# A change to a kernel

A Trainium2 kernel in raw Bass. Each change is traced through the code before it is run; then its result is given, and at the end why.

## The inputs

From the reference program:

~~~python
D_MODEL = 1024
BATCH = 1
SEQ = 256
DEPTH = 2
CHUNK = 64
Q_BLOCK = 128
N_A_LAYERS = DEPTH // 2
N_B_LAYERS = DEPTH - N_A_LAYERS
RWKV_HEAD = 64
RWKV_HEADS = D_MODEL // RWKV_HEAD
DECAY_LORA = 64
ICLR_LORA = 64
GATE_LORA = 160
LNX_EPS = 64e-5
MLA_HEADS = 16
QK_NOPE = 64
QK_ROPE = 32
V_HEAD = 64
Q_LORA = 384
KV_LORA = 256
ROPE_THETA = 10000.0
NEG_INF = -1e30
D_FF = 2816
CONV_W = 3
NORM_EPS = 1e-6
ROPE_THETA_2 = 500000.0
ROPE_FRACTION = 4
N_MIXERS = 2
DIFF_HEAD_DIM = 64
DIFF_HEADS = D_MODEL // (2 * DIFF_HEAD_DIM)
DIFF_V_DIM = 2 * DIFF_HEAD_DIM
DSA_HEAD_DIM = 64
DSA_HEADS = D_MODEL // DSA_HEAD_DIM
DSA_Q_RANK = D_MODEL // 4
IDX_HEADS = 8
IDX_DIM = 64
TOPK_MAX = 256
D_FF_2 = 4 * D_MODEL
N_DIFF_LAYERS = (DEPTH + 1) // 2
N_DSA_LAYERS = DEPTH // 2
_drawn_inputs = setup_inputs
def setup_inputs(seed=0):
    out = dict(first_inputs(seed))
    for name, value in second_inputs(seed + 1).items():
        if name != "x":
            out[name + "_2"] = value
    return out
def setup_inputs(seed=0):
    import zlib
    import numpy as np
    out = dict(_drawn_inputs(seed))
    spreads = {}
    factors = {'ffn_conv_b': 4.873,
     'a_w1': 6.473,
     'a_w2': 6.807,
     'norm_mix_2': 4.338,
     'norm_mlp_2': 3.507,
     'diff_q_norm_2': 8.0,
     'diff_k_norm_2': 8.0,
     'diff_lam_q1_2': 4.913,
     'diff_lam_k1_2': 8.0,
     'diff_subln_2': 5.899,
     'dsa_cq_norm_2': 7.153,
     'dsa_q_norm_2': 8.0,
     'dsa_k_norm_2': 8.0}
    for name, (base, spread) in spreads.items():
        noise = np.random.default_rng([zlib.crc32(name.encode()), seed]).standard_normal(out[name].shape)
        drawn = base * np.exp(spread * noise) if base else spread * noise
        out[name] = __import__('jax').numpy.asarray(drawn.astype(out[name].dtype))
    for name, factor in factors.items():
        out[name] = (out[name] * factor).astype(out[name].dtype)
    return out
~~~

## The kernel

This version passes the check below. Parts that the changes do not touch are left out, as marked.

~~~python
from contextlib import ExitStack
import math
import numpy as np
import concourse.bass as bass
from concourse import mybir
F32 = mybir.dt.float32
F32R = mybir.dt.float32r
I32 = mybir.dt.int32
ALU = mybir.AluOpType
ACT = mybir.ActivationFunctionType
AX_X = mybir.AxisListType.X
P = 128
# ... lines 13 to 15 left out
KT = D // P
DFF = 2816
DFF2 = 4096
H = 16
# ... lines 20 to 49 left out
    at, out = 0, {}
# ... lines 51 to 54 left out
def program(nc, d, out_d):
    COL, NCOL = offsets(COLS)
    ROW, NROW = offsets(ROWS)
    CON, NCON = offsets(CONSTS)
    ctx = ExitStack()
    with ctx:
# ... lines 61 to 66 left out
        def over(name, base, at, shape, dt=F32R):
            return nc.alloc_sbuf_tensor_at(name, shape, dt, offset=place[base] + 4 * at)
        def sem(name):
            return ctx.enter_context(nc.semaphore(name))
        ps = ctx.enter_context(nc.psum_tensor("ps", [P, 8, 512], F32))
        ringA = sb("ringA", [P, 2, 4096])
        ringB = sb("ringB", [P, 2, 4096])
# ... lines 74 to 77 left out
        rows = sb("rows", [P, NROW])
# ... lines 79 to 99 left out
        def row(name):
            a, n = ROW[name]
            return rows[:, a:a + n]
# ... lines 103 to 116 left out
        con_in = sem("con_in")
        const_in = sem("const_in")
        x_in = sem("x_in")
        a_loaded = [sem("a_loaded0"), sem("a_loaded1")]
        b_loaded = [sem("b_loaded0"), sem("b_loaded1")]
        a_used = sem("a_used")
        ah_rdy = sem("ah_rdy")
        al_rdy = sem("al_rdy")
        bh_rdy = sem("bh_rdy")
        bl_rdy = sem("bl_rdy")
        b_used = sem("b_used")
        ht_rdy = sem("ht_rdy")
        out_done = sem("out_done")
        dve_c = sem("dve_c")
        act_c = sem("act_c")
        ss_rdy = sem("ss_rdy")
        sd_rdy = sem("sd_rdy")
        rms_rdy = sem("rms_rdy")
        xn_rdy = sem("xn_rdy")
        tp_rdy = sem("tp_rdy")
        hv_rdy = sem("hv_rdy")
        ha_rdy = sem("ha_rdy")
        job_rdy = sem("job_rdy")
        job_out = sem("job_out")
        m_rdy = sem("m_rdy")
        msd_rdy = sem("msd_rdy")
        x_done = sem("x_done")
        f1_rdy = sem("f1_rdy")
        gc_rdy = sem("gc_rdy")
        ge_rdy = sem("ge_rdy")
        h_rdy = sem("h_rdy")
        xs_rdy = sem("xs_rdy")
        wk = {n: sem("wk_" + n) for n in
              ["ang", "cs",
               "sq", "rkp",
               "lc", "kkn",
               "exp",
               "ops", "clr",
# ... lines 155 to 160 stand in the diff
               ["tsm", "src",
                "src2", "osd",
                "osq",
                "sc", "s", "e",
                "p",
                "pt", "pte",
                "o", "ov",
                "ix", "ixr", "ixs"]}
        def kview(name, w):
            return d[name].rearrange("(k p) n -> p k n", p=P)
        def std(name, n0, n):
            v = kview(name, n)
            return [(0, 4, n, v[:, 0:4, n0:n0 + n]), (4 * n, 4, n, v[:, 4:8, n0:n0 + n])]
        A = []
        a_at = {}
        def add(name, loads):
            a_at.setdefault(name, len(A))
            A.append(loads)
        add("lora", std("w_lora", 0, 2 * LORA + GLORA))
        for w in ("w_k", "w_r", "w_v"):
            for c in range(2):
                add(w, std(w, c * 512, 512))
        for c in range(2):
            add("wo0", std("a_w_o", c * 512, 512))
        a_at["ffn0"] = len(A)
        A += [None] * 11
# ... lines 187 to 196 left out
        a_at["ffn1"] = len(A)
# ... lines 198 to 202 left out
        a_at["mlp0"] = len(A)
# ... lines 204 to 213 left out
        G0 = {"ffn0": 0, "ffn1": 11, "mlp0": 22, "mlp1": 30}
        NCH = {"ffn0": 11, "ffn1": 11, "mlp0": 8, "mlp1": 8}
        def chunk_walk(eng, name, step):
# ... lines 217 to 219 left out
            pairs = (n - 3) // 2
            with eng.Fori(0, pairs) as i:
                step(i * 2 + 2, 0)
                step(i * 2 + 3, 1)
            for c in range(2 + 2 * pairs, n):
                step(c, c % 2)
        JOBS = [("lora", 2), ("k", 4), ("wz", 4), ("az", 4), ("r", 4), ("kk", 4), ("v", 2),
                ("bonus", 1), ("v2", 2), ("bk", 4), ("kvd", 2), ("qd", 2), ("ckv", 1), ("kvu", 8), ("cq", 2), ("qu", 8),
                ("qk1", 16), ("din", 12), ("qk2", 8), ("sin", 10), ("scq", 1), ("uq", 6), ("ixt", 3),
                ("qk3", 8)]
        J, NJ = offsets(JOBS)
# ... lines 231 to 239 left out
        MI = {n: i for i, n in enumerate(["o0", "ffn0", "o1", "ffn1", "o2", "mlp0", "o3", "mlp1"])}
# ... lines 241 to 243 left out
        INST = ["ffn0", "ffn1", "mlp0", "mlp1"]
# ... lines 245 to 262 left out
        for w, n in [("wo0", 2), ("ffn0", 11), ("wo1", 2), ("ffn1", 11), ("din", 6), ("wo2", 2),
                     ("mlp0", 8), ("sin", 5), ("wo3", 2), ("mlp1", 8)]:
            for c in range(n):
# ... lines 266 to 277 left out
                else:
                    a_free.append((m_rdy, 2 * (MI["o" + w[2]] + 1)))
# ... lines 280 to 313 left out
        R = [ringB[:, i // 2, 2048 * (i % 2):2048 * (i % 2) + 2048] for i in range(4)]
# ... lines 315 to 331 left out
            lane.update(M=lane["N2T"], MT=lane["N4T"], M2=lane["N2"], M2T=lane["N4"], M4T=lane["N8"])
            for i, r in enumerate(["R", "u0", "u1"]):
                lane[r] = lo2[:, n * 768 + i * 256:n * 768 + i * 256 + 256]
            lanes.append(lane)
        ht = xnflat[:, 0:512]
        gc = xnflat[:, 512:1024].rearrange("p (g n) -> p g n", g=2)
        ge = xnflat[:, 1024:1536].rearrange("p (g n) -> p g n", g=2)
        rl = xnflat[:, 512:1536].rearrange("p (g n) -> p g n", g=2)
        c = Carve()
        m_down = c(576).rearrange("p (t n) -> p t n", t=2)
        m_ckvn = c(512).rearrange("p (t n) -> p t n", t=2)
        m_ckvT = c(512).rearrange("p (k n) -> p k n", k=2)
        m_qd = c(768).rearrange("p (t n) -> p t n", t=2)
        m_cqn = c(768).rearrange("p (t n) -> p t n", t=2)
        m_cqT = c(768).rearrange("p (k n) -> p k n", k=3)
        m_k = c(3072).rearrange("p (t h n) -> p t h n", t=2, h=H)
        m_q = c(3072).rearrange("p (t h n) -> p t h n", t=2, h=H)
        m_rt = c(1024)
        m_KT = ringB[:, 0, :].rearrange("p (h t) -> p h t", h=H)
        m_QT = ringB[:, 1, :].rearrange("p (h t) -> p h t", h=H)
        hT2 = m_QT.rearrange("p h t -> p (h t)")[:, 0:2048].rearrange("p (k t) -> p k t", k=KT)
        m_v = rows[:, ROW["lnx_w"][0]:ROW["lnx_w"][0] + 2048].rearrange("p (t n) -> p t n", t=2)
        m_soft = c(3456)
        c = Carve(8192)
        d_p = c(6144).rearrange("p (j t n) -> p j t n", j=3, t=2)
        d_soft = c(3456)
# ... lines 358 to 365 stand in the diff
        s_cqn = c(512).rearrange("p (t n) -> p t n", t=2)
        s_cqT = c(512).rearrange("p (k n) -> p k n", k=2)
        s_ki = c(256).rearrange("p (t j n) -> p t j n", t=2, j=2)
        s_KIT = c(256)
        s_rt = c(512)
        s_rtp = d_rt[:, 0:512]
        s_acc = c(384)
        s_w = c(384)
        s_sel = c(384)
        assert c.at <= 16384
        c.at = 16384
        s_soft = c(3456)
        s_ixr = c(768).rearrange("p (j n) -> p j n", j=2)
# ... lines 379 to 394 stand in the diff
            return ap.unsqueeze(axis).to_broadcast(shape)
        STEPS = [("sb", "v"), ("sk", "v"), ("sn", "v"), ("N2", "a"), ("N2T", "a"), ("E2", "v"),
                 ("N4", "a"), ("N4T", "a"), ("E3", "v"), ("N8", "a"), ("E4", "v"), ("M", "a"),
                 ("MT", "v"), ("M2", "a"), ("M2T", "a"), ("M4T", "v"), ("rhs", "a"), ("y0", "a"),
                 ("y1", "v"), ("y2", "v"), ("U", "v"), ("Y", "a"), ("S", "v")]
        BANKS = {"sb": (0, 1), "sk": (2, 3), "sn": (0, 1), "N2": (2,), "N2T": (3,), "E2": (0,),
                 "N4": (1,), "N4T": (2,), "E3": (3,), "N8": (0,), "E4": (1,), "M": (2,), "MT": (3,),
                 "M2": (0,), "M2T": (1,), "M4T": (2,), "rhs": (3, 0), "y0": (1,), "y1": (2,),
                 "y2": (3,), "U": (0,), "Y": (1, 2), "S": (3,)}
        ORDER = [(u, name, e) for pair in range(4) for name, e in STEPS
                 for u in (2 * pair, 2 * pair + 1) if name != "S" or u < 4]
        PE_N = {(u, name): n + 1 for n, (u, name, _) in enumerate(ORDER)}
        EV_N = {}
        for e in "va":
            for n, (u, name, _) in enumerate([o for o in ORDER if o[2] == e]):
                EV_N[u, name] = (wk["cpv"] if e == "v" else wk["cpa"], n + 1)
        def heads_of(u):
            g = u % 4
            return u // 4, [(0, 2 * g, 0), (1, 2 * g + 1, 0), (2, 2 * g, 64), (3, 2 * g + 1, 64)]
        def lane_bank(u, name, i=0):
            return 4 * (u % 2) + BANKS[name][i]
        block = ctx.enter_context(nc.Block())
        @block.sync
        def _(sp):
            sp.dma_start(x[:, :, :], d["x"].rearrange("(t p) n -> p t n", p=P)).then_inc(x_in, 16)
            sp.dma_start(con[:, :], d["con"]).then_inc(con_in, 16)
            sp.dma_start(cols[:, :], d["cols"]).then_inc(con_in, 16)
            def load_a(i):
# ... lines 423 to 425 left out
                for off, k, n, src in A[i]:
                    dst = ringA[:, i % 2, off:off + k * n].rearrange("p (k n) -> p k n", k=k)
                    sp.dma_start(dst, src).then_inc(a_loaded[i % 2], 16)
            def ffn_loads(w, gate_up):
                n = INST.index(w)
                a0, g0 = a_at[w], G0[w]
                def load_a(ch, par=None):
# ... lines 433 to 439 left out
                    dst = ringA[:, ap, :].rearrange("p (k j n) -> p k j n", k=KT, j=2)
                    if gate_up:
                        wi = d["ffn_w_in%d" % n].rearrange("(k p) m -> p k m", p=P)
                        for j in range(2):
                            sp.dma_start(dst[:, :, j, :], wi[:, :, bass.ds(ch * 256 + j * DFF, 256)]
                                         ).then_inc(a_loaded[ap], 16)
                    else:
                        wi = d["mlp_w1_%d" % (n - 2)].rearrange("(k p) m -> p k m", p=P)
                        dst = ringA[:, ap, :].rearrange("p (k n) -> p k n", k=KT)
                        for j in range(2):
                            sp.dma_start(dst[:, 4 * j:4 * j + 4, :],
                                         wi[:, 4 * j:4 * j + 4, bass.ds(ch * 512, 512)]
                                         ).then_inc(a_loaded[ap], 16)
                def step(ch, par):
                    bp = (g0 + par) % 2
                    if isinstance(ch, int) and ch < 2:
                        if ch == 0:
                            load_a(0)
                            load_a(1)
                            sp.wait_ge(m_rdy, 2 * MI[w])
# ... lines 460 to 466 left out
                    dst = ringB[:, bp, 0:2048 * kk_].rearrange("p (j k n) -> p j k n", j=2, k=kk_)
                    for j in range(2):
                        src = wo[bass.ds((ch * 2 + j) * kk_ * P, kk_ * P), :].rearrange(
                            "(k p) m -> p k m", p=P)
                        sp.dma_start(dst[:, j], src).then_inc(b_loaded[bp], 16)
# ... lines 472 to 474 left out
            for dst, src in [(w2_sb, d["a_w2"]), (a2_sb, d["a_a2"]), (g2a_sb, d["a_g2"][0:P, :]),
                             (g2b_sb, d["a_g2"][P:GLORA, :]), (posi[:, :], d["positions"]),
                             (masks[:, :, :], d["masks"].rearrange("p (m t) -> p m t", m=len(MASKS))),
                             (rows[:, :], d["rows"].to_broadcast([P, NROW]))]:
                sp.dma_start(dst, src).then_inc(const_in, 16)
# ... lines 480 to 482 left out
            for i in range(a_at["kvd"], a_at["ffn1"]):
                load_a(i)
            ffn_loads("ffn1", True)
            for i in range(a_at["din"], a_at["mlp0"]):
                load_a(i)
            ffn_loads("mlp0", False)
# ... lines 489 to 491 left out
            for t in range(NT):
                sp.wait_ge(x_done, 14 + t + 1)
# ... lines 494 to 497 left out
        def _(pe):
# ... lines 499 to 501 left out
            def turn16(name):
                if name in ("o1", "o3"):
                    pe.wait_ge(pre["ov"], {"o1": 16, "o3": 40}[name])
                for t in range(NT):
                    if name in XN:
                        pe.wait_ge(xn_rdy, 2 * XN[name] + t + 1)
                    for k in range(KT):
                        o = (k % 2) * T + t * P
                        dst = ps[:, tbank(name, k // 2), o:o + P]
                        if name in NI:
                            last = mm(dst, x[:, t, k * P:(k + 1) * P], diag[:, t, :],
                                      start=True, stop=True)
                        else:
                            last = nc.tensor.transpose(dst, xn[:, t, k * P:(k + 1) * P], ident)
# ... lines 516 to 571 left out
            def out_proj(n):
                a = a_at["wo%d" % n]
                mi = MI["o%d" % n]
                if mi:
                    pe.wait_ge(x_done, 2 * mi)
# ... lines 577 to 580 left out
            def ffn(w, nf):
# ... lines 582 to 608 left out
                def second(ch, half, first_one=False, last_one=False):
                    pe.wait_ge(bl_rdy, ch * 2 + (2 * g0 + half + 1))
                    pe.wait_ge(h_rdy, ch * 2 + (2 * g0 + half + 1))
                    if first_one and MI[w]:
                        pe.wait_ge(x_done, 2 * MI[w])
# ... lines 614 to 627 left out
                n_in = {"ffn0": "nf0", "ffn1": "nf1", "mlp0": "nm0", "mlp1": "nm1"}[w]
# ... lines 629 to 704 left out
            for t in range(NT):
                for k in range(KT):
                    last = mm(ps[:, b, t * H + 2 * k:t * H + 2 * k + 2],
# ... lines 708 to 841 left out
            def attend(layer, qt, kt, v, dv, softs):
                _, pr, pT = soft(softs)
                diff = layer == 1
                per = 2 if diff else 1
                u0, h0 = 16 * layer, [0, 16, 24][layer]
                def scores(u):
                    if u0 + u >= 4:
                        pe.wait_ge(pre["s"], u0 + u - 3)
                    b = 2 + (u0 + u) % 4
                    q, k = qt(u), kt(u)
                    mm(ps[:, b, 0:P], q[:, 0:P], k[:, 0:P], start=True, stop=True)
                    mm(ps[:, b, P:3 * P], q[:, P:T], k[:, :], start=True, stop=True
                       ).then_inc(pre["sc"], 1)
                def turn(h):
                    if diff:
                        pe.wait_ge(pre["p"], h + 1)
                    else:
                        pe.wait_ge(pre["e"], u0 + h + 1)
                    if h0 + h >= 2:
                        pe.wait_ge(pre["pte"], h0 + h - 1)
                    b = 6 + (h0 + h) % 2
                    for i in range(3):
                        last = nc.tensor.transpose(ps[:, b, i * P:(i + 1) * P],
                                                   pr[:, (per * h) % 4, i * P:(i + 1) * P], ident)
                    last.then_inc(pre["pt"], 1)
                def out(h):
                    pe.wait_ge(pre["pte"], h0 + h + 1)
                    if h0 + h >= 2:
                        pe.wait_ge(pre["ov"], h0 + h - 1)
                    b = (h0 + h) % 2
                    w = pT[:, (h0 + h) % 2, :]
                    mm(ps[:, b, 0:dv], w[:, 0:P], v(0, h), start=True, stop=True)
                    mm(ps[:, b, dv:2 * dv], w[:, P:2 * P], v(0, h), start=True, stop=False)
                    mm(ps[:, b, dv:2 * dv], w[:, 2 * P:3 * P], v(1, h), start=False, stop=True
                       ).then_inc(pre["o"], 1)
                heads = 16 // per
                for u in range(3 * per):
                    scores(u)
                for h in range(heads):
                    turn(h)
                    if h:
                        out(h - 1)
                    for u in range(per * (h + 3), min(per * (h + 4), 16)):
                        scores(u)
                out(heads - 1)
# ... lines 887 to 889 left out
            token_jobs(a_at["qd"], J["qd"][0], hT, KT, [Q_LORA])
            small_turn(J["ckv"][0], m_ckvn, 2, 1)
            pe.wait_ge(job_out, J["ckv"][0] + 1)
            token_jobs(a_at["kvu"], J["kvu"][0], m_ckvT, 2, [512] * 4)
            small_turn(J["cq"][0], m_cqn, 3, 2)
            pe.wait_ge(job_out, J["cq"][0] + 2)
            for s in range(2):
                token_jobs(a_at["qu"] + s, J["qu"][0] + 4 * s, m_cqT, 3, [384, 384])
            pe.wait_ge(job_out, J["qk1"][0])
            pe.wait_ge(pre["src"], 1)
            turn_blocks(J["qk1"][0], [((lambda t, s=s, h=h: s[:, t, h, :]), QD)
                                      for s in (m_q, m_k) for h in range(H)])
            pe.wait_ge(job_out, J["qk1"][0] + 16)
            attend(0, lambda u: m_QT[0:QD, u, :], lambda u: m_KT[0:QD, u, :],
                   lambda t, h: m_v[:, t, h * 64:(h + 1) * 64], 64, m_soft)
            turn16("o1")
            out_proj(1)
            turn16("nf1")
            ffn("ffn1", 1)
            turn16("n2")
            for s in range(6):
                split_jobs(a_at["din"] + s, J["din"][0] + 2 * s, "n2" if s == 0 else None)
            pe.wait_ge(pre["src"], 2)
            pe.wait_ge(hd_rdy, 1)
            turn_blocks(J["qk2"][0], [((lambda t, i=i, k=k: d_p[:, i, t, k * P:(k + 1) * P]), P)
                                      for i in range(2) for k in range(8)])
# ... lines 916 to 922 stand in the diff
            turn16("nm0")
            ffn("mlp0", 2)
            turn16("n3")
            for s in range(5):
                split_jobs(a_at["sin"] + s, J["sin"][0] + 2 * s, "n3" if s == 0 else None)
            small_turn(J["scq"][0], s_cqn, 2, 3)
            pe.wait_ge(job_out, J["scq"][0] + 1)
            token_jobs(a_at["uq"], J["uq"][0], s_cqT, 2, [512] * 3)
            pe.wait_ge(pre["src"], 3)
            turn_blocks(J["ixt"][0], [((lambda t, k=k: s_qi[:, t, k * P:(k + 1) * P]), P)
                                      for k in range(4)] +
                        [((lambda t: s_ki[:, t, :, :].rearrange("p j n -> p (j n)")), P)])
            pe.wait_ge(job_out, J["ixt"][0] + 3)
            for i in range(IDX_H):
                if i >= 3:
                    pe.wait_ge(pre["ixr"], i - 2)
                b = 3 + i % 3
                q = half(s_QIT, i)
                kx = s_KIT[64 * (i % 2):64 * (i % 2) + 64, :]
                mm(ps[:, b, 0:P], q[:, 0:P], kx[:, 0:P], start=True, stop=True)
                mm(ps[:, b, P:3 * P], q[:, P:T], kx, start=True, stop=True).then_inc(pre["ix"], 1)
            pe.wait_ge(pre["ixr"], 8)
            pe.wait_ge(hd_rdy, 3)
# ... lines 946 to 952 stand in the diff
            turn16("nm1")
            ffn("mlp1", 2)
        @block.scalar
        def _(act):
            chain = [0]
            A_ = nc.scalar.activation
            def link(ins):
                chain[0] += 1
                ins.then_inc(act_c, 1)
                act.wait_ge(act_c, chain[0])
            eps = con[:, CON["eps"][0]:CON["eps"][0] + 1]
            eps_l = con[:, CON["eps"][0] + 1:CON["eps"][0] + 2]
            def root(name, out, in_, n, e):
                act.wait_ge(ss_rdy, SD[name] + 1)
                if e is None:
                    ins = A_(out, in_, ACT.Sqrt, scale=1.0 / n)
                else:
                    ins = A_(out, in_, ACT.Sqrt, bias=e, scale=1.0 / n)
                ins.then_inc(sd_rdy, 1)
            primed = [56]
            def prime(func):
                A_(st[:, primed[0]:primed[0] + 1], eps, func)
                primed[0] += 1
            def norm(name):
                n = NI[name]
                for t in range(NT):
                    if n:
                        act.wait_ge(x_done, 2 * (n - 1) + t + 1)
# ... lines 981 to 985 left out
            def turned(name, gain, gain2=None):
                n = TI[name]
                for k in range(4, 8):
# ... lines 989 to 994 left out
                    else:
                        nc.scalar.copy(hT[:, k, :], src).then_inc(ha_rdy, 1)
# ... lines 997 to 1005 left out
            def job(j, *copies):
                act.wait_ge(job_rdy, j + 1)
                for f in copies:
                    last = f(ps[:, bank(j), :])
                last.then_inc(job_out, 1)
            def turned_split(name, gain=None):
                n = TI[name]
                for b in range(4):
                    act.wait_ge(tp_rdy, 4 * n + b + 1)
                    if gain is None:
                        last = nc.scalar.copy(hTh[:, 2 * b:2 * b + 2, :].rearrange("p k t -> p (k t)"),
# ... lines 1017 to 1021 left out
            def round_slot(a, half):
# ... lines 1023 to 1026 left out
                nc.scalar.copy(k_half(Ah[:, half, :], a, 0), k_half(ringA[:, a % 2, :], a, half)
                               ).then_inc(ah_rdy, 1)
            def round_a(w, ch, par, half):
# ... lines 1030 to 1034 left out
                nc.scalar.copy(a_split(w, Ah, half), a_half(w, ap, half)).then_inc(ah_rdy, 1)
            def round_b(w, ch, par, half):
# ... lines 1037 to 1039 left out
                if not isinstance(ch, int) or ch >= 1:
                    act.wait_ge(b_used, b_used_at(w, ch + -1, half))
                nc.scalar.copy(Bh[:, half, 0:n], ringB[:, bp, half * n:(half + 1) * n]
                               ).then_inc(bh_rdy, 1)
            def ffn_start(w, half):
                act.wait_ge(*a_free[S0[w] + half - 2])
                round_a(w, 0, 0, half)
            def ffn(w, gelu):
                g0 = G0[w]
                round_b(w, 0, 0, 0)
                def step(ch, par):
                    last = isinstance(ch, int) and ch == NCH[w] - 1
                    for half in range(2):
                        n = ch * 2 + (2 * g0 + half + 1)
                        if not last:
                            round_a(w, ch + 1, 1 - par, half)
                        if gelu:
                            act.wait_ge(gc_rdy, n)
                            A_(ge[:, half, :], gc[:, half, :], ACT.Gelu_apprx_tanh
                               ).then_inc(ge_rdy, 1)
                        else:
                            act.wait_ge(f1_rdy, n)
                            act.wait_ge(h_rdy, n + -2)
                            A_(rl[:, half, :], ps[:, 4 + half, :], ACT.Relu).then_inc(ge_rdy, 1)
                        if half == 0:
                            round_b(w, ch, par, 1)
# ... lines 1066 to 1071 stand in the diff
                    job(j + s, lambda p, o=o: nc.scalar.copy(o, p))
            def v_copies(j, half):
                for t in range(NT):
                    o = vtok[:, t * D + half * 512:t * D + half * 512 + 512]
                    job(j + t, lambda p, o=o: nc.scalar.copy(o, p))
            act.wait_ge(con_in, 32)
            prime(ACT.Sqrt)
            norm("n0")
            turned("n0", "g0_mix")
            j = J["lora"][0]
            job(j, lambda p: A_(lT[0:LORA, 0:T], p[0:LORA, 0:T], ACT.Tanh),
                lambda p: nc.scalar.copy(lT[0:LORA, T:2 * T], p[0:LORA, T:2 * T]))
            job(j + 1, lambda p: A_(sigg[:, 0:T], p[:, 0:T], ACT.Sigmoid),
                lambda p: A_(sigg[0:GLORA - P, T:2 * T], p[0:GLORA - P, T:2 * T], ACT.Sigmoid))
            feature_copies(J["k"][0], kT_)
            j = J["wz"][0]
            for dst, bias in ((zs, "w0"), (aT, "a0")):
                for s in range(4):
                    job(j, *[lambda p, q=q: A_(fm(dst)[:, 2 * s + q, :], p[:, q * T:(q + 1) * T],
                                               ACT.Sigmoid, bias=col(bias, 2 * s + q))
                             for q in range(2)])
                    j += 1
            act.wait_ge(wk["ang"], 1)
            A_(cs2[:, :, :, :], cs2[:, :, :, :], ACT.Sin).then_inc(wk["cs"], 1)
            feature_copies(J["r"][0], rT)
            for s in range(4):
                job(J["kk"][0] + s, lambda p: A_(xnflat[:, s * 512:(s + 1) * 512], p, ACT.Sqrt))
# ... lines 1099 to 1104 left out
            job(J["bonus"][0], lambda p: nc.scalar.copy(bon, p[:, 0:32]))
# ... lines 1106 to 1109 left out
            for m in range(2):
                for s in range(2):
                    o = btk[:, m, s * 512:(s + 1) * 512]
                    job(j, lambda p, o=o: nc.scalar.copy(o, p))
                    j += 1
            for u, name, e in ORDER:
# ... lines 1116 to 1120 left out
                if name == "rhs":
                    for i in range(2):
                        last = nc.scalar.copy(L["R"][:, i * P:(i + 1) * P],
                                              ps[:, lane_bank(u, name, i), 0:P])
                elif name == "y0":
                    last = nc.scalar.copy(L["u0"], ps[:, lane_bank(u, name), 0:T])
                elif name == "Y":
                    for i in range(2):
                        yv = ytok.rearrange("p (c k i v) -> p c k i v", c=2, k=KT, i=2)
                        k = hs[0][1]
                        last = nc.scalar.copy(yv[:, ch, k:k + 2, i, :],
                                              ps[:, lane_bank(u, name, i), 0:P].rearrange(
                                                  "p (k v) -> p k v", k=2))
                else:
                    last = nc.scalar.copy(L[name], ps[:, lane_bank(u, name), :])
# ... lines 1136 to 1153 left out
            def attend(layer, softs):
                s_, pr, pT = soft(softs)
                diff = layer == 1
                per = 2 if diff else 1
                u0, h0 = 16 * layer, [0, 16, 24][layer]
                def turned_p(h):
                    act.wait_ge(pre["pt"], h0 + h + 1)
                    nc.scalar.copy(pT[:, (h0 + h) % 2, :], ps[:, 6 + (h0 + h) % 2, 0:384]
                                   ).then_inc(pre["pte"], 1)
                def squares(h):
                    act.wait_ge(pre["ov"], h0 + h + 1)
                    for t in range(NT):
                        o = (8 * t + h) * P
                        ins = A_(d_sq[:, o:o + P], xn[:, t, h * P:(h + 1) * P], ACT.Square,
                                 accum_out=st[:, 24 + 8 * t + h:25 + 8 * t + h])
                    return ins
                for u in range(16):
                    if layer == 0 and u in (3, 7):
                        round_slot(a_at["wo1"], u // 4)
                    act.wait_ge(pre["s"], u0 + u + 1)
                    nm = st[:, 64 + 2 * u:66 + 2 * u]
                    sm = st[:, 96 + 2 * u:98 + 2 * u]
                    i = u % 4
                    A_(pr[:, i, 0:P], s_[:, (u0 + u) % 3, 0:P], ACT.Exp, bias=nm[:, 0:1],
                       accum_out=sm[:, 0:1])
                    A_(pr[:, i, P:384], s_[:, (u0 + u) % 3, P:384], ACT.Exp, bias=nm[:, 1:2],
                       accum_out=sm[:, 1:2]).then_inc(pre["e"], 1)
                    if diff and u % 2 and u >= 3:
                        turned_p(u // 2 - 1)
                        if u >= 9:
                            squares(u // 2 - 4)
                    if not diff and u:
                        turned_p(u - 1)
                turned_p(16 // per - 1)
                prime(ACT.Sqrt)
                if diff:
                    for h in range(4, 8):
                        ins = squares(h)
                    link(ins)
# ... lines 1193 to 1195 left out
            for t in range(NT):
                job(j + t, lambda p: nc.scalar.copy(m_down[:, t, :], p[:, 0:288]))
            root("ckv", st[:, 18:20], st[:, 16:18], KV_LORA, eps)
            for t in range(NT):
                job(J["qd"][0] + t, lambda p: nc.scalar.copy(m_qd[:, t, :], p[:, 0:Q_LORA]))
            j = J["ckv"][0]
            job(j, *[lambda p, k=k: A_(m_ckvT[:, k, :], p[:, k * T:(k + 1) * T], ACT.Copy,
# ... lines 1203 to 1205 left out
            for q in range(4):
                for t in range(NT):
                    def kpart(p):
                        return nc.scalar.copy(m_k[:, t, 4 * q:4 * q + 4, 0:64],
                                              p.rearrange("p (h n) -> p h n", h=4)[:, :, 0:64])
                    def vpart(p):
                        return nc.scalar.copy(
                            m_v[:, t, q * 256:(q + 1) * 256].rearrange("p (h n) -> p h n", h=4),
                            p.rearrange("p (h n) -> p h n", h=4)[:, :, 64:128])
                    job(j, kpart, vpart)
                    j += 1
            j = J["cq"][0]
            job(j, *[lambda p, k=k: A_(m_cqT[:, k, :], p[:, k * T:(k + 1) * T], ACT.Copy,
                                       scale=col("q_n", k)) for k in range(2)])
            job(j + 1, lambda p: A_(m_cqT[:, 2, :], p[:, 0:T], ACT.Copy, scale=col("q_n", 2)))
            j = J["qu"][0]
            for q in range(4):
                for t in range(NT):
                    job(j, lambda p: nc.scalar.copy(m_q[:, t, 4 * q:4 * q + 4, :],
# ... lines 1225 to 1228 left out
            for dst in (m_QT, m_KT):
                for s in range(8):
                    job(j, lambda p: nc.scalar.copy(
                        dst[0:QD, 2 * s:2 * s + 2, :].rearrange("p h t -> p (h t)"), p[0:QD, :]))
                    j += 1
            attend(0, m_soft)
            turned_split("o1")
            for half in range(2):
                round_slot(a_at["wo1"] + 1, half)
            ffn_start("ffn1", 0)
            res_root(2)
            norm("nf1")
            turned_split("nf1", "g1_ffn")
            ffn_start("ffn1", 1)
            ffn("ffn1", True)
            prime(ACT.Sqrt)
            round_slot(a_at["din"], 0)
            res_root(3)
            norm("n2")
            turned_split("n2", "n0_mix")
            round_slot(a_at["din"], 1)
            j = J["din"][0]
            for s in range(6):
                a = a_at["din"] + s + 1
                round_slot(a, 0)
                if s == 2:
                    head_root("dq", 0)
                elif s == 4:
                    head_root("dk", 1)
                for t in range(NT):
                    job(j, lambda p: nc.scalar.copy(
                        d_p[:, s // 2, t, (s % 2) * 512:(s % 2) * 512 + 512], p))
                    j += 1
# ... lines 1262 to 1273 stand in the diff
            for half in range(2):
                round_slot(a_at["wo2"] + 1, half)
            ffn_start("mlp0", 0)
            norm("nm0")
            turned_split("nm0", "n0_mlp")
            ffn_start("mlp0", 1)
            ffn("mlp0", False)
            prime(ACT.Sqrt)
            round_slot(a_at["sin"], 0)
            norm("n3")
            turned_split("n3", "n1_mix")
            round_slot(a_at["sin"], 1)
            j = J["sin"][0]
            for s in range(5):
                w = min(512, DSA_IN - 512 * s)
                if s < 4:
                    round_slot(a_at["sin"] + s + 1, 0)
                if s == 3:
                    head_root("sk", 1)
                for t in range(NT):
                    job(j, lambda p: nc.scalar.copy(s_p[:, t, s * 512:s * 512 + w], p[:, 0:w]))
                    j += 1
                if s < 4:
                    round_slot(a_at["sin"] + s + 1, 1)
                if s == 0:
                    root("scq", st[:, 18:20], st[:, 16:18], DSA_Q, eps)
            job(J["scq"][0], *[lambda p, k=k: A_(s_cqT[:, k, :], p[:, k * T:(k + 1) * T], ACT.Copy,
                                                 scale=col("cq_n", k)) for k in range(2)])
            root("kidx", st[:, 22:24], st[:, 20:22], 64, eps)
            j = J["uq"][0]
            for q in range(3):
                for t in range(NT):
                    dst = s_q[:, t, q * 512:(q + 1) * 512] if q < 2 else s_qi[:, t, :]
                    job(j, lambda p: nc.scalar.copy(dst, p))
                    j += 1
            head_root("sq", 0)
            for half in range(2):
                round_slot(a_at["wo3"], half)
            j = J["ixt"][0]
            for s in range(2):
                job(j, lambda p: nc.scalar.copy(
                    s_QIT[:, 2 * s:2 * s + 2, :].rearrange("p h t -> p (h t)"), p))
                j += 1
            job(j, lambda p: nc.scalar.copy(s_KIT, p[:, 0:T]))
            for i in range(IDX_H):
                act.wait_ge(pre["ix"], i + 1)
# ... lines 1320 to 1331 stand in the diff
                round_slot(a_at["wo3"] + 1, half)
            ffn_start("mlp1", 0)
            norm("nm1")
            turned_split("nm1", "n1_mlp")
            ffn_start("mlp1", 1)
            ffn("mlp1", False)
        @block.gpsimd
        def _(pool):
            chain = [0]
            G = nc.gpsimd
            def link(ins):
                chain[0] += 1
                ins.then_inc(pool_c, 1)
                pool.wait_ge(pool_c, chain[0])
            def heads(src, gain, tmp, inv=None):
                x4 = src.rearrange("p t (h n) -> p t h n", h=H)
                if inv is not None:
                    for t in range(NT):
                        ins = G.tensor_tensor(x4[:, t], x4[:, t],
                                              bc(inv[:, 16 * t:16 * t + 16], 2, 64), ALU.mult)
                    link(ins)
                for t in range(NT):
                    ins = G.tensor_tensor(x4[:, t], x4[:, t], bc(row(gain), 1, H), ALU.mult)
                link(ins)
                for t in range(NT):
                    x1, x2 = x4[:, t, :, 0:8], x4[:, t, :, 8:16]
                    cos, sin = bc(cs2[:, 0, t, :], 1, H), bc(cs2[:, 1, t, :], 1, H)
                    tm = [tmp[:, i * 128:(i + 1) * 128].rearrange("p (h n) -> p h n", h=H)
                          for i in range(4)]
                    G.tensor_tensor(tm[0], x1, cos, ALU.mult)
                    G.tensor_tensor(tm[1], x2, sin, ALU.mult)
                    G.tensor_tensor(tm[2], x1, sin, ALU.mult)
                    link(G.tensor_tensor(tm[3], x2, cos, ALU.mult))
                    G.tensor_tensor(x1, tm[0], tm[1], ALU.subtract)
                    ins = G.tensor_tensor(x2, tm[2], tm[3], ALU.add)
# ... lines 1367 to 1372 stand in the diff
                pool.wait_ge(ah_rdy, n + 1)
                G.tensor_tensor(k_half(Al[:, half, :], a, 0), k_half(ringA[:, a % 2, :], a, half),
                                k_half(Ah[:, half, :], a, 0).bitcast(F32), ALU.subtract
                                ).then_inc(al_rdy, 1)
# ... lines 1377 to 1386 stand in the diff
            heads(s_q, "sq", s_rtp, inv=st[:, 128:160])
            for half in range(2):
                rest_slot(a_at["wo3"], half)
        @block.vector
        def _(dve):
            chain = [0]
            V = nc.vector
            def link(ins):
                chain[0] += 1
                ins.then_inc(dve_c, 1)
                dve.wait_ge(dve_c, chain[0])
            def norm(name, tiles=range(NT)):
                for t in tiles:
                    dve.wait_ge(rms_rdy, 2 * NI[name] + t + 1)
                    link(V.reciprocal(st[:, 4 + t:5 + t], st[:, 2 + t:3 + t]))
                    V.tensor_scalar(diag[:, t, :], ident, st[:, 4 + t:5 + t], None, ALU.mult
                                    ).then_inc(xn_rdy, 1)
            def turned(name, gain, gain2=None):
                n = TI[name]
                for k in range(4):
                    dve.wait_ge(tp_rdy, 4 * n + k // 2 + 1)
                    src = ps[:, tbank(name, k // 2), (k % 2) * T:(k % 2) * T + T]
                    if gain2:
                        V.tensor_scalar(hT2[:, k, :], src, col(gain2, k), None, ALU.mult)
                    if gain:
                        ins = V.tensor_scalar(hT[:, k, :], src, col(gain, k), None, ALU.mult)
# ... lines 1413 to 1417 left out
            def res_norm(mi, gain, following):
                for t in range(NT):
# ... lines 1420 to 1425 left out
                    V.tensor_tensor(x[:, t, :], x[:, t, :], xn[:, t, :], ALU.add).then_inc(x_done, 1)
                dve.wait_ge(x_done, 2 * mi + 2)
            def res_plain(mi):
                for t in range(NT):
                    dve.wait_ge(m_rdy, 2 * mi + t + 1)
                    V.tensor_tensor(x[:, t, :], x[:, t, :], mview(t), ALU.add).then_inc(x_done, 1)
                dve.wait_ge(x_done, 2 * mi + 2)
# ... lines 1433 to 1456 left out
            def rest_b(w, ch, par, half):
                n = b_len(w)
                dve.wait_ge(bh_rdy, ch * 2 + (2 * G0[w] + half + 1))
                V.tensor_tensor(Bl[:, half, 0:n], ringB[:, (G0[w] + par) % 2, half * n:(half + 1) * n],
# ... lines 1461 to 1648 left out
            for u, name, e in ORDER:
# ... lines 1650 to 1654 left out
                if name in ("sb", "sk"):
                    for i in range(2):
                        p4 = ps[:, lane_bank(u, name, i), :].rearrange("p (q j t) -> p q j t", q=2, j=2)
                        for j, (dst, m) in enumerate((("NdT", "dstrict"), ("rb", "incl"))
                                                     if name == "sb" else
                                                     (("ak", "strict"), ("rk", "incl"))):
                            last = V.copy_predicated(h4(L[dst], i), bc(mask(m), 1, 2), p4[:, :, j, :])
# ... lines 1662 to 1673 left out
                elif name in ("y1", "y2", "U"):
                    src, dst = ("u1", "u0") if name == "y2" else ("u0", "u1")
                    last = V.tensor_tensor(L[dst], L[src], ps[:, lane_bank(u, name), 0:T], ALU.add)
# ... lines 1677 to 1707 left out
            def attend(layer, dv, softs, scale, add):
# ... lines 1709 to 1711 left out
                def out(h):
                    dve.wait_ge(pre["o"], h0 + h + 1)
                    b = (h0 + h) % 2
                    for t in range(NT):
                        dst = xn[:, t, h * dv:(h + 1) * dv]
                        src = ps[:, b, t * dv:(t + 1) * dv]
                        if diff:
                            ins = V.tensor_copy(dst, src)
                        else:
                            ins = V.tensor_scalar(dst, src, st[:, 128 + 2 * h + t:129 + 2 * h + t],
# ... lines 1722 to 1770 left out
            def rms_tiles(name, src, n, at, dst, scale=None):
                for t in range(NT):
                    ins = V.tensor_tensor_reduce(dst[:, t, :], src[:, t, :], src[:, t, :], 1.0, 0.0,
# ... lines 1774 to 1777 left out
                for t in range(NT):
                    ins = V.tensor_scalar(dst[:, t, :], src[:, t, :], st[:, at + t:at + t + 1], None,
# ... lines 1780 to 1802 left out
            for t in range(NT):
                V.tensor_copy(m_k[:, t, :, 64:96], bc(m_down[:, t, 256:288], 1, H))
# ... lines 1805 to 1807 left out
            for t in range(NT):
                rotate(m_q[:, t, :, 64:80], m_q[:, t, :, 80:96], bc(cos1[:, t, :], 1, H),
                       bc(sin1[:, t, :], 1, H), quarters(m_rt, H, 16), last=(t == 1))
            dve.wait_ge(job_out, J["qk1"][0] + 16)
            attend(0, 64, m_soft, 1.0 / math.sqrt(QD), cst("amask"))
# ... lines 1813 to 1818 left out
            ffn_start("ffn1", 0)
            turned_split("nf1", "g1_ffn")
            ffn_start("ffn1", 1)
            ffn("ffn1", 1)
            rest_slot(a_at["din"], 0)
            res_norm(3, "g1_fres", "n2")
            def heads(src, t=None):
                if t is None:
                    return src.rearrange("p t (h n) -> p t h n", h=H)
                return src[:, t, :].rearrange("p (h n) -> p h n", h=H)
            def head_squares(src, i, tmp):
                t4 = tmp[:, i * 2048:(i + 1) * 2048].rearrange("p (t h n) -> p t h n", t=2, h=H)
# ... lines 1831 to 1847 left out
            def head_gain(src, gain):
                for t in range(NT):
                    s3 = heads(src, t)
                    ins = V.tensor_tensor(s3, s3, bc(row(gain), 1, H), ALU.mult)
# ... lines 1852 to 1861 left out
            for i in range(2):
                last = V.tensor_tensor_reduce(d_rt[:, i * 64:(i + 1) * 64],
                                              rows[:, a + 128 * i:a + 128 * i + 64],
                                              rows[:, a + 128 * i + 64:a + 128 * i + 128], 1.0, 0.0,
# ... lines 1866 to 1888 left out
            rope2(d_p[:, 1], H, d_rt, last=True)
            attend(1, P, d_soft, HD ** -0.5, cst("amask"))
# ... lines 1891 to 1903 left out
            ffn_start("mlp0", 0)
            turned_split("nm0", "n0_mlp")
            ffn_start("mlp0", 1)
            ffn("mlp0")
# ... lines 1908 to 1920 left out
            head_squares(s_k, 1, s_sq)
            rest_slot(a_at["sin"] + 4, 0)
            head_sums(1, s_sq, 3)
# ... lines 1924 to 1933 left out
            head_squares(s_q, 0, s_sq)
            head_sums(0, s_sq, 4)
# ... lines 1936 to 1962 left out
            attend(2, 64, s_soft, HD ** -0.5, s_sel)
# ... lines 1964 to 1999 left out
def kernel(**inputs):
# ... lines 2001 to 2019 left out
    arrays = {
        "x": g["x"][0], "positions": tiles(g["positions_2"]), "con": con, "masks": masks,
        "cols": np.concatenate([tiles(parts[n]) for n, _ in COLS], axis=1),
        "rows": np.concatenate([rws[n].reshape(1, -1) for n, _ in ROWS], axis=1),
# ... lines 2024 to 2045 left out
~~~

## The check

Each version is built for the chip and then run in the instruction-level simulator with its race detector on. The run must end, and the outputs must be finite and agree with the reference within bounds. A version can fail by a data race, a semaphore race, a deadlock, NaN or inf, wrong values, a read of memory that it has not written, or a refusal by the build. The simulator fills memory that was never written with NaN and refuses most reads of bytes that still belong to an earlier tile.

## Change 1, to the kernel above

~~~diff
--- before.py
+++ after.py
@@ -155,6 +155,7 @@
                "mm", "cpv", "cpa",
                "g", "cv"]}
         pool_c = sem("pool_c")
+        qz_rdy = sem("qz_rdy")
         hd_go = sem("hd_go")
         hd_rdy = sem("hd_rdy")
         pre = {n: sem("at_" + n) for n in
@@ -358,8 +359,8 @@
         c.at = 18432
         d_rt = c(1024)
         d_lam = c(8)
-        d_QT = ringB[:, 0, 0:2048].rearrange("p (k t) -> p k t", k=8)
-        d_KT = ringB[:, 0, 2048:4096].rearrange("p (k t) -> p k t", k=8)
+        d_QZ = ringB[:, 0, :].rearrange("p (h t) -> p h t", h=H)
+        KT8 = rows[:, 0:2048].rearrange("p (k t) -> p k t", k=8)
         d_sq = ringB[:, 1, :]
         c = Carve(8192)
         s_p = c(2 * DSA_IN).rearrange("p (t n) -> p t n", t=2)
@@ -379,16 +380,16 @@
         s_q = ringB[:, 0, 0:2048].rearrange("p (t n) -> p t n", t=2)
         s_qi = ringB[:, 0, 2048:3072].rearrange("p (t n) -> p t n", t=2)
         s_QIT = ringB[:, 0, 3072:4096].rearrange("p (k t) -> p k t", k=4)
-        qk_at = ringB[:, 1, :]
-        s_QT = qk_at[:, 0:2048].rearrange("p (k t) -> p k t", k=8)
-        s_KT = qk_at[:, 2048:4096].rearrange("p (k t) -> p k t", k=8)
-        s_sq = qk_at
+        s_QZ = ringB[:, 1, :].rearrange("p (h t) -> p h t", h=H)
+        s_sq = rows[:, 2048:6144]
         def soft(r):
             return (r[:, 0:1152].rearrange("p (j n) -> p j n", j=3),
                     r[:, 1152:2688].rearrange("p (j n) -> p j n", j=4),
                     r[:, 2688:3456].rearrange("p (j n) -> p j n", j=2))
         def fm(ap):
             return ap.rearrange("p (k t) -> p k t", k=KT)
+        def pairs(ap):
+            return ap.rearrange("p (k i) t -> p k i t", i=2)
         def bc(ap, axis, n):
             shape = list(ap.shape)
             shape.insert(axis, n)
@@ -916,7 +917,7 @@
             pe.wait_ge(job_out, J["qk2"][0] + 8)
             def half(ap, u):
                 return ap[64 * (u % 2):64 * (u % 2) + 64, u // 2, :]
-            attend(1, lambda u: half(d_QT, u), lambda u: half(d_KT, u),
+            attend(1, lambda u: d_QZ[:, u, :], lambda u: KT8[:, u // 2, :],
                    lambda t, h: d_p[:, 2, t, h * P:(h + 1) * P], P, d_soft)
             turn16("o2")
             out_proj(2)
@@ -946,7 +947,7 @@
             turn_blocks(J["qk3"][0], [((lambda t, s=s, k=k: s[:, t, k * P:(k + 1) * P]), P)
                                       for s in (s_q, s_p[:, :, 256:1280]) for k in range(8)])
             pe.wait_ge(job_out, J["qk3"][0] + 8)
-            attend(2, lambda u: half(s_QT, u), lambda u: half(s_KT, u),
+            attend(2, lambda u: s_QZ[:, u, :], lambda u: KT8[:, u // 2, :],
                    lambda t, h: s_p[:, t, 1280 + h * 64:1280 + (h + 1) * 64], 64, s_soft)
             turn16("o3")
             out_proj(3)
@@ -1066,6 +1067,16 @@
                         elif not last:
                             round_b(w, ch + 1, 1 - par, 0)
                 chunk_walk(act, w, step)
+            def turned_heads(j, qz, n):
+                act.wait_ge(qz_rdy, n)
+                for s in range(4):
+                    job(j + s, *[lambda p, i=i: nc.scalar.copy(
+                        pairs(qz)[64 * i:64 * i + 64, 2 * s:2 * s + 2, i, :],
+                        p[64 * i:64 * i + 64, :].rearrange("p (k t) -> p k t", k=2))
+                        for i in range(2)])
+                for s in range(4):
+                    job(j + 4 + s, lambda p: nc.scalar.copy(
+                        KT8[:, 2 * s:2 * s + 2, :].rearrange("p k t -> p (k t)"), p))
             def feature_copies(j, dst):
                 for s in range(4):
                     o = dst[:, 512 * s:512 * s + 512]
@@ -1262,12 +1273,7 @@
                 round_slot(a, 1)
             act.wait_ge(pre["src2"], 1)
             A_(d_lam[:, 2:4], d_lam[:, 0:2], ACT.Exp).then_inc(pre["osd"], 1)
-            j = J["qk2"][0]
-            for dst in (d_QT, d_KT):
-                for s in range(4):
-                    job(j, lambda p: nc.scalar.copy(
-                        dst[:, 2 * s:2 * s + 2, :].rearrange("p h t -> p (h t)"), p))
-                    j += 1
+            turned_heads(J["qk2"][0], d_QZ, 1)
             attend(1, d_soft)
             A_(st[:, 40:56], st[:, 24:40], ACT.Sqrt, bias=eps, scale=0.5 / HD).then_inc(pre["osd"], 1)
             turned_split("o2", "sub")
@@ -1320,12 +1326,7 @@
                 if i >= 2:
                     act.wait_ge(pre["ixs"], i - 1)
                 A_(s_ixr[:, i % 2, :], ps[:, 3 + i % 3, 0:384], ACT.Relu).then_inc(pre["ixr"], 1)
-            j = J["qk3"][0]
-            for dst in (s_QT, s_KT):
-                for s in range(4):
-                    job(j, lambda p: nc.scalar.copy(
-                        dst[:, 2 * s:2 * s + 2, :].rearrange("p h t -> p (h t)"), p))
-                    j += 1
+            turned_heads(J["qk3"][0], s_QZ, 2)
             attend(2, s_soft)
             turned_split("o3")
             for half in range(2):
@@ -1367,6 +1368,10 @@
                     if t == 0:
                         link(ins)
                 ins.then_inc(hd_rdy, 1)
+            def empty_halves(qz, n):
+                link(G.memset(pairs(qz)[64:128, :, 0, :], 0.0))
+                G.memset(pairs(qz)[0:64, :, 1, :], 0.0).then_inc(qz_rdy, 1)
+                pool.wait_ge(qz_rdy, n)
             def rest_slot(a, half):
                 n = 2 * SPLIT[a] + half
                 pool.wait_ge(al_rdy, n)
@@ -1377,10 +1382,14 @@
             pool.wait_ge(wk["cs"], 1)
             for half in range(2):
                 rest_slot(a_at["wo1"], half)
+            pool.wait_ge(x_done, 2 * MI["ffn1"] + 2)
+            empty_halves(d_QZ, 1)
             pool.wait_ge(hd_go, 1)
             heads(d_p[:, 0], "dq", d_rt[:, 512:1024])
             for half in range(2):
                 rest_slot(a_at["wo2"], half)
+            pool.wait_ge(x_done, 2 * MI["mlp0"] + 2)
+            empty_halves(s_QZ, 2)
             pool.wait_ge(hd_go, 2)
             heads(s_p[:, :, 256:1280], "sk", s_rtp)
             pool.wait_ge(hd_go, 3)
~~~

### Trace

1. The hunks in order.
 - Semaphore `qz_rdy` is added.
 - `d_QT`/`d_KT` (the two halves of ringB slot 0) become `d_QZ` (all of slot 0, [128,16,256]) and `KT8` (`rows[:, 0:2048]`, [128,8,256]).
 - `s_QT`/`s_KT` (slot 1) become `s_QZ` (all of slot 1). `s_sq` moves from slot 1 to `rows[:, 2048:6144]`. `pairs` is added.
 - The two `attend` calls on the tensor engine take 128-partition operands instead of 64-partition halves.
 - The scalar block gains `turned_heads`, which replaces two copy loops.
 - The pool block gains `empty_halves`, called after `x_done` waits for `ffn1` and `mlp0`.

2. Shapes of `turned_heads`. `pairs(qz)` is [128,8,2,256]. For s=0, i=1 the destination is partitions 64..127, k=0..1, i=1, so heads 1 and 3. The source is PSUM partitions 64..127 of the job bank, 512 columns viewed as [64,2,256]. Both are 64x2x256. For s=3 the slice is k=6..7, heads 12..15, which ends at 16. Start partitions are 0 and 64 on both sides, and the writes go to SBUF in a 4-byte dtype. These shapes agree.

3. Does the new product equal the old one? Head u=5 formerly took partitions 64..127 of block 2 for Q and K. Now `d_QZ[:, 5, :]` has k=2, i=1: values in 64..127 and zeros in 0..63. `KT8[:, 2, :]` holds heads 4 and 5. The sum over 128 partitions is head 5's dot product plus 0 times head 4's finite K. Head 0 and head 15 follow the same rule. `scores` slices `q[:, 0:P]` and `k[:, 0:P]`, both 128 wide, and `q[:, P:T]` against 256 columns into `P:3*P` of one bank, as before. The values agree.

4. Are all bytes of QZ written? The memsets cover (64..127, i=0) and (0..63, i=1) for all k; the copies cover (0..63, i=0) and (64..127, i=1). The four quarters tile the slot without overlap. `KT8` gets 4 jobs of 512 columns on all partitions, so 2048 columns. No unwritten byte is read.

5. Job counts. `turn_blocks` for qk2 issues Q blocks k=0..7, then K blocks, two blocks of 256 columns per job: 4 Q jobs and 4 K jobs. `turned_heads` handles j..j+3, then j+4..j+7. Each `job` increments `job_out` once, on the last copy, so the printed `pe.wait_ge(job_out, J["qk2"][0] + 8)` still matches. With two copies in a Q job the first carries no increment, but ScalarE is strict FIFO and the second copy is behind it. The existing `job(j, kpart, vpart)` has the same shape, and 8 for qk3 matches too.

6. Does the zeroing reach the tensor engine in order? `link` on the first memset waits for `pool_c`; the second memset increments `qz_rdy`. The Pool cores are thus waited on between the two, and the regions are disjoint anyway. The scalar block does `act.wait_ge(qz_rdy, n)` before the first copy, and the tensor engine waits for `job_out`. The chain pool, scalar, tensor is complete for n=1 and n=2.

7. Can the first memset hit ringB while `ffn1` still reads it? `MI["ffn1"]` is 3, so the wait is for 8. `x_done` 8 comes from the vector add after the final `m_rdy` of ffn1. The tensor engine's `second` waits on `bl_rdy`, whose producer waits on `bh_rdy`, and these are the reads of ringB. Every weight load and read of slot 0 lies behind that. Next loads: `ffn_loads("mlp0")` executes `sp.wait_ge(m_rdy, 2 * MI[w])`, 10, before its first B load. That is the out projection of layer 2, behind `attend(1)`. Slot 0 is free throughout the window.

8. Second zeroing: `MI["mlp0"]` is 5, the wait is for 12, and the same argument covers slot 1. The mlp1 loads wait for `m_rdy` 14, after `attend(2)`. Within the window, does anything use slot 1? The old `s_sq` did, through `head_squares(s_k, 1, s_sq)`; it now lies in `rows`. `s_q`, `s_qi` and `s_QIT` lie in slot 0. `d_sq`, written by the scalar squares of layer 1, precedes the mlp0 weights. In the first window `d_sq` is slot 1 and `d_QZ` slot 0, so head squares and memset are disjoint. `hT2` and `m_QT` belong to the earlier attention part as far as the lines are printed.

9. Moving data into `rows`. `m_v` already overwrites 2048 columns from `lnx_w`. The order of `ROWS` is left out. Which rows live in 0..6143? The printed names show `g1_fres` used by `res_norm(3, ...)`; residuals 4 to 7 look plain from `res_plain`, though their calls are unprinted. Two lnx rows and four residual gains at 1024 each would make exactly 6144 columns. In any order of those six, all are dead after `x_done` 8, and `KT8` is written after that. `row("sq")`, `row("sk")` and the lambda rows must lie beyond 6143; this cannot be confirmed from the printed lines. The sizes fit that reading exactly.

10. Overlap inside `rows`: `s_sq` part 1 is 4096..6143 and part 0 is 2048..4095, while `KT8` is 0..2047. The tensor engine's layer 1 reads of `KT8` precede its qk3 turns, whose `job_rdy` the scalar copies wait for. Its last reads of `m_v` precede qk2's `job_rdy` likewise. Write after read is ordered.

11. Deadlock? Pool waits for `x_done` 8 after the two wo1 rests, and ffn1's printed residual work comes from scalar, vector and tensor. The later `hd_go` 1 depends on din jobs, which come after that residual, so the new wait adds no cycle. For 12, pool has already delivered the wo2 rests, and the printed mlp0 path takes its low parts through `rest_b` on vector. The scalar wait on `qz_rdy` sits behind work that pool does earlier than `heads`. No cycle.

12. Semaphore values: only pool increments `qz_rdy`. Could the second increment meet the wait for 1? The second follows `x_done` 12, which needs scalar work issued after that wait. The added `pool_c` links use the same `chain` counter, so later waits stay exact.

13. Removed waits: the old copy loops had only the `job` waits, which stay. Names `d_QT`, `d_KT`, `s_QT`, `s_KT`, `qk_at` have no printed use left.

14. Legality: a Pool memset to SBUF at start partitions 64 and 0, 64 partitions, free pattern [512,8],[1,256]. GpSimd touches no PSUM here. The dtype is that of ringB, and the definition of `sb` is left out; the Trainium skill does not say whether a memset in float32r is refused. Zero is exactly representable after any rounding. This remains a small open point, along with the row order.

15. Weighing: no certain fault is found. The riskiest new access is the early memset of ringB by pool, closed by `pool.wait_ge(x_done, 2 * MI["ffn1"] + 2)` together with the `m_rdy` wait before the next B loads. The forecast is that the version should pass, with residual risk in the unprinted `ROWS` order and the memset dtype.

Verdict before the run: it passes the check (chance of passing: 80 in 100).

### Result

The version passed the check. It also gave the right result on a Trainium2 chip.

## Why change 1 passed

A near version failed with a data race:

~~~text
RaceCondition: Serialization hazard (Pool instruction with Q7 core 0 writing SBUF partitions 64-79 then Pool instruction with Q7 core 4 writing SBUF partitions 64-79): the earlier instruction is Pool instruction #8 and engine Pool is only synchronized with Pool instructions through #7 when the current instruction issues; two Q7 cores both reading, or both writing, the same 16 SBUF partitions at the same time can corrupt data and hang the Pool engine (seen on trn2 hardware). Make the Pool engine wait for the earlier instruction's completion before it issues the current one.
Earlier instruction:
[cut]
~~~

From that version to this one:

~~~diff
--- before.py
+++ after.py
@@ -1369,7 +1369,8 @@
                         link(ins)
                 ins.then_inc(hd_rdy, 1)
-            def empty_halves(qz):
-                G.memset(pairs(qz)[64:128, :, 0, :], 0.0)
+            def empty_halves(qz, n):
+                link(G.memset(pairs(qz)[64:128, :, 0, :], 0.0))
                 G.memset(pairs(qz)[0:64, :, 1, :], 0.0).then_inc(qz_rdy, 1)
+                pool.wait_ge(qz_rdy, n)
             def rest_slot(a, half):
                 n = 2 * SPLIT[a] + half
@@ -1383,5 +1384,5 @@
                 rest_slot(a_at["wo1"], half)
             pool.wait_ge(x_done, 2 * MI["ffn1"] + 2)
-            empty_halves(d_QZ)
+            empty_halves(d_QZ, 1)
             pool.wait_ge(hd_go, 1)
             heads(d_p[:, 0], "dq", d_rt[:, 512:1024])
@@ -1389,5 +1390,5 @@
                 rest_slot(a_at["wo2"], half)
             pool.wait_ge(x_done, 2 * MI["mlp0"] + 2)
-            empty_halves(s_QZ)
+            empty_halves(s_QZ, 2)
             pool.wait_ge(hd_go, 2)
             heads(s_p[:, :, 256:1280], "sk", s_rtp)
~~~

The delicate place is `link(G.memset(pairs(qz)[64:128, :, 0, :], 0.0))`. Its operand starts at partition 64, so Q7 core 0 writes 64-79. The Pool work that follows in `heads` starts at partition 0 over all partitions, so there core 4 writes 64-79. The destination addresses need not overlap. The deciding rule comes from the message: two cores both reading or both writing the same 16 partitions at once can corrupt data and hang Pool. The GPSIMD page adds that consecutive Pool instructions are no barrier between cores.

The near version had a bare memset there. Its message says Pool was synchronized only through #7 when the later instruction issued. The earlier one, #8, is likely this memset, and the later one likely the first full-width `heads` instruction. `pool.wait_ge(hd_go, 1)` did not cover #8.

Now `link` increments `pool_c` and waits on it, so the start-64 memset has finished before Pool issues more. `pool.wait_ge(qz_rdy, n)`, called with 1 and 2, also completes the second memset. That one starts at 0, so its cores 0 to 3 keep the partitions they have in full-width work; whether its wait is needed was not run. Before each call, the `x_done` waits for 8 and 12 stand after the full-width rests; the message's "through #7" fits that for the first call.

The trace in hindsight. The forecast was right, but the pass was reached without the real risk. Step 6 came nearest: it saw the `pool_c` wait, yet compared only the two memsets ("the regions are disjoint anyway") and never the start-64 memset with the later full-width `heads` work. It left out `pool.wait_ge(qz_rdy, n)`. Step 15 put the main risk in the early reuse of ringB instead. Its counts 8, 10, 12 and 14, and the 16 heads covered, recount correctly. Step 9 rested on the left-out `ROWS` order and a guess of six 1024-column rows; step 11 relied partly on left-out `hd_go` lines. The pass shows that this memset builds, and shows no harmful row overlap in this run, but does not confirm the guessed row order.

To carry over. When a change adds a GpSimd instruction whose operand starts at a nonzero partition, map the Q7 cores from that start and, where it and other Pool work give the same 16 partitions to different cores that both read or both write them, check that Pool waits for the earlier instruction's completion before it issues the later one, even if the addresses are disjoint.
